# A change to a kernel

A Trainium2 kernel in Tile. Each change is traced through the code before it is run; then its result is given, and at the end why.

## The inputs

From the reference program:

~~~python
D_MODEL = 1024
BATCH = 1
SEQ = 512
DEPTH = 1
CHUNK = 64
D_MIX = D_MODEL
D_MLSTM = D_MIX // 2
N_MLSTM_HEADS = 4
DH_MLSTM = D_MLSTM // N_MLSTM_HEADS
CONV_W = 4
D_GMLP = D_MIX - D_MLSTM
N_GMLP_GROUPS = 8
DG_GMLP = D_GMLP // N_GMLP_GROUPS
GMLP_BLOCK = 128
D_IN = 4 * D_MLSTM + 2 * N_MLSTM_HEADS + 2 * D_GMLP
N_EXPERT_GROUPS = 4
EXPERTS_PER_GROUP = 8
N_EXPERTS = N_EXPERT_GROUPS * EXPERTS_PER_GROUP
TOP_K = 2
D_FF_EXPERT = 512
MOE_BLOCK = 128
EPS = 1e-6
DEPTH_2 = 2
N_MIXERS = 2
N_HGRN_LAYERS = (DEPTH_2 + 1) // 2
N_ATTN_LAYERS = DEPTH_2 // 2
HGRN_EXPAND = 128
HGRN_HEADS = D_MODEL // HGRN_EXPAND
HGRN_KEY_DIM = HGRN_EXPAND
HGRN_VAL_DIM = D_MODEL // HGRN_HEADS
HGRN_QK_WIDTH = HGRN_HEADS * HGRN_KEY_DIM
HGRN_V_WIDTH = HGRN_HEADS * HGRN_VAL_DIM
HGRN_IN_WIDTH = 2 * HGRN_QK_WIDTH + 2 * HGRN_V_WIDTH
HGRN_CHUNK = 64
ATTN_HEAD_DIM = 128
DILATED_GROUPS = ((128, 1), (512, 4), (2048, 16))
HEADS_PER_GROUP = 4
N_GROUPS = len(DILATED_GROUPS)
def setup_inputs(seed=0):
    out = dict(first_inputs(seed))
    for name, value in second_inputs(seed + 1).items():
        if name != "x":
            out[name + "_2"] = value
    return out
def setup_inputs(seed=0):
    import zlib
    import numpy as np
    out = dict(_drawn_inputs(seed))
    spreads = {}
    factors = {'b_igate': 64.0,
     'g_gmlp_v': 128.384,
     'b_spatial': 200.0,
     'b_router_group': 3.001,
     'b_router_expert': 3.042,
     'norm_mix_2': 3.174,
     'norm_ffn_2': 3.084,
     'hgrn_lb_logits_2': 2.816,
     'hgrn_out_norm_2': 4.092,
     'final_norm_2': 7.119}
    for name, (base, spread) in spreads.items():
        noise = np.random.default_rng([zlib.crc32(name.encode()), seed]).standard_normal(out[name].shape)
        drawn = base * np.exp(spread * noise) if base else spread * noise
        out[name] = __import__('jax').numpy.asarray(drawn.astype(out[name].dtype))
    for name, factor in factors.items():
        out[name] = (out[name] * factor).astype(out[name].dtype)
    return out
~~~

## The kernel

This version passes the check below. Parts that the changes do not touch are left out, as marked.

~~~python
from contextlib import ExitStack
import math
import numpy as np
import concourse.bass as bass
import concourse.tile as tile
from concourse import mybir
import concourse._compat as _compat
def _warn_once_fixed(msg, *args, **kwargs):
    pass
_compat.warn_once_per_call_stack = _warn_once_fixed
_compat.log.warn_once_per_call_stack = _warn_once_fixed
FT = mybir.dt.float32
FR = mybir.dt.float32r
BF = mybir.dt.bfloat16
I32 = mybir.dt.int32
AF = mybir.ActivationFunctionType
OP = mybir.AluOpType
AX = mybir.AxisListType
# ... lines 19 to 21 left out
MAGIC = float(0x5F3759DF)
def unit_list(ws):
    return [(w, u) for w in ws for u in range(2)]
class Kern:
    def __init__(s, tc, a):
        s.tc, s.nc, s.a = tc, tc.nc, a
        s.slot = 0
    def rsqrt(s, ss, scale, n, out=None):
        v, sm = s.nc.vector, s.small
        m = sm.tile([128, n], FT, name=f"rs_m{n}")
        v.tensor_scalar(m, ss, scale, EPS, op0=OP.mult, op1=OP.add)
        if out is None:
            y = sm.tile([128, n], FT, name=f"rs_y{n}")
        else:
            y = out
        v.tensor_scalar(y.bitcast(I32), m.bitcast(I32), -0.5, MAGIC, op0=OP.mult, op1=OP.add)
        v.tensor_scalar(m, m, -0.5, None, op0=OP.mult)
        t = sm.tile([128, n], FT, name=f"rs_t{n}")
        for _ in range(3):
            if n == 1:
                v.scalar_tensor_tensor(t, y, m, y, op0=OP.mult, op1=OP.mult)
            else:
                v.tensor_mul(t, y, y)
                v.tensor_mul(t, t, m)
            v.scalar_tensor_tensor(y, t, 1.5, y, op0=OP.add, op1=OP.mult)
        return y
    def evac_split(s, H, L, src, g=None):
        if g is None:
            s.nc.scalar.copy(H, src)
            s.nc.vector.tensor_sub(L, src, H.bitcast(FT))
        else:
            s.nc.scalar.activation(H, src, AF.Copy, scale=g)
            s.nc.vector.scalar_tensor_tensor(L, src, g, H.bitcast(FT), op0=OP.mult, op1=OP.subtract)
    def wload(s, src):
        tag = s.slots[s.slot % len(s.slots)]
        s.slot += 1
        if tag is None:
            w = []
            for i, nm in enumerate(("wH", "wL")):
                t = s.whl.tile([128, 1024], FR, name=nm)
                t = t.bitcast(FT)
                s.nc.sync.dma_start(t, src[:, i * 1024:(i + 1) * 1024])
# ... lines 64 to 67 left out
        s.nc.sync.dma_start(w, src)
        return w
    def wgain(s, src):
        pool, tag = s.slots[s.slot % len(s.slots)]
        s.slot += 1
        w = pool.tile([128, 2048], FT, name="raw", tag=tag, bufs=1)
        return s.row_bcast(w[:, 0:1024], src, 1024)
# ... lines 75 to 78 left out
    def wsplit(s, w, u, g=None):
        with s.tc.high_priority(offset=s.ahead):
            H = s.whl.tile([128, 1024], FR, name="wH")
            L = s.whl.tile([128, 1024], FR, name="wL")
            if g is None:
# ... lines 84 to 86 left out
                    s.evac_split(H[:, k * 512:(k + 1) * 512], L[:, k * 512:(k + 1) * 512],
                                 w[:, u * 1024 + k * 512:u * 1024 + (k + 1) * 512], g[:, k:k + 1])
        return H, L
    def split_x(s):
        H = s.xp.tile([128, 8, 512], FR, name="xH")
        L = s.xp.tile([128, 8, 512], FR, name="xL")
        return H, L
    def transpose_rows(s, h, i, x, halves=(0, 4)):
        nc = s.nc
        for k in halves:
            ps = s.ps.tile([128, 4, 128], FT, name="aux")
            for kk in range(4):
# ... lines 99 to 110 stand in the diff
            s.nc.tensor.transpose(ps[:, i], rc[:, i:i + 1].to_broadcast([128, 128]), s.ident)
        rb = pool.tile([128, 512], FT, name="rb")
        s.nc.scalar.copy(rb, ps.rearrange("p a b -> p (a b)"))
        return rb
    def norm_x(s, h):
        x = s.split_x()
        rc = s.small.tile([128, 4], FT, name="rc", bufs=2)
        with s.tc.high_priority(offset=400):
            for i in range(4):
                s.transpose_rows(h, i, x)
        for i in range(4):
            s.row_scales(h, rc, i)
        return x, rc
    def col(s, pool, src, n, name):
        t = pool.tile([128, n], FT, name=name)
        s.nc.scalar.dma_start(t, src)
        return t
    def dense(s, units, act, token_major, ks=None, blocks=False, g=None, order=None, pre=None):
        nc = s.nc
        out = []
        for _ in range(4):
            o = s.pm.tile([128, 512], FT, name="mm")
# ... lines 133 to 136 left out
        def split(ui):
            if ui not in W:
                w, u = units[ui]
                W[ui] = s.wsplit(w, u, None if g is None else g[:, 2 * ui:2 * ui + 2])
            return W[ui]
        seen = [0] * 4
        for k, j in order or [(k, j) for k in range(n) for j in range(4)]:
            H, L = split(k // 2)
            ka = k if ks is None else ks[k]
            c = (k % 2) * 512
            if token_major:
                js = j if blocks else slice(j * 128, (j + 1) * 128)
# ... lines 149 to 154 left out
            for p, (l, r) in enumerate(ops):
# ... lines 156 to 158 left out
    def add_h(s, h, i, n, o, rc=None):
        hs = h[:, i, n * 512:(n + 1) * 512]
        with s.tc.high_priority(offset=s.evac):
            if rc is None:
                s.nc.vector.tensor_add(hs, o, hs)
            else:
                s.nc.vector.scalar_tensor_tensor(hs, o, rc[:, i:i + 1], hs, op0=OP.mult, op1=OP.add)
    def out_rows(s, h, w, act, k0=0, rc=None):
# ... lines 167 to 169 left out
        for i in range(4):
            js = slice(i * 128, (i + 1) * 128)
            for n in range(2):
                o = s.pm.tile([128, 512], FT, name="mm")
                H, L = W[n]
                for k in range(2):
                    ws = slice(k * 512, (k + 1) * 512)
                    for p, (l, r) in enumerate(((aH, H), (aH, L), (aL, H))):
                        nc.tensor.matmul(o, l[:, k0 + k, js], r[:, ws], start=(k == 0 and p == 0), stop=(k == 1 and p == 2))
                s.add_h(h, i, n, o, rc)
    def out_half(s, h, n, w, act, ks, rc=None, tiles=False):
        order = [(k, i) for i in range(4) for k in range(4)] if tiles else None
# ... lines 182 to 193 stand in the diff
    def bcast(s, pool, src, n, tag="big", bufs=3):
        t = pool.tile([128, n], FT, name="bc", tag=tag, bufs=bufs)
        return s.row_bcast(t, src, n)
def mixer(s, h, later):
    nc, a, tc = s.nc, s.a, s.tc
    v = nc.vector
    cst = s.mx
    x = s.split_x()
    Wv = []
    for i in range(4):
        nc.sync.dma_start(h[:, i], a["x"][i * 128:(i + 1) * 128])
# ... lines 205 to 207 left out
    rc = s.small.tile([128, 4], FT, name="rc", bufs=2)
    for i in range(4):
        s.transpose_rows(h, i, x)
    for i in range(4):
        s.row_scales(h, rc, i)
# ... lines 213 to 225 left out
    sel = cst.tile([36, 4, 128], FR, name="sel")
    nc.gpsimd.dma_start(sel, a["sel36"])
    nc.gpsimd.affine_select(wsp, wsp, pattern=[[0, 8], [1, 128]], compare_op=OP.is_ge, fill=0.0, base=0,
# ... lines 229 to 232 left out
    o = s.dense(unit_list(Wv), x, True, g=g1, order=first)
    for i in range(4):
        nc.scalar.activation(va[:, i, :, 0:128], o[i].rearrange("p (h d) -> p h d", h=4), AF.Copy, scale=rc[:, i:i + 1])
    rb = s.spread(rc, cst)
# ... lines 237 to 239 left out
    for c in range(2):
        o = s.dense(unit_list([s.wload(a["w_in"][2 * c + 2 + i]) for i in range(2)]), x, False, g=g1)
        for j in range(4):
# ... lines 243 to 246 left out
            v.tensor_scalar(acc, xq[:, 3:515], cv[:, f, 3:4], None, op0=OP.mult)
            for i in range(3):
                v.scalar_tensor_tensor(acc, xq[:, i:i + 512], cv[:, f, i:i + 1], acc, op0=OP.mult, op1=OP.add)
            nc.scalar.activation(qk[:, f], acc, AF.Silu)
    later()
    wH = s.whl.tile([128, 8, 128], FR, name="wH")
    wL = s.whl.tile([128, 8, 128], FR, name="wL")
    for k in range(8):
        s.evac_split(wH[:, k], wL[:, k], wif[:, k], g1[:, k:k + 1])
    gp = s.pm.tile([128, 512], FT, name="mm")
    for k in range(8):
        for p, (l, r) in enumerate(((wH, x[0]), (wH, x[1]), (wL, x[0]))):
# ... lines 259 to 261 left out
    for b, dst in ((0, ir), (1, lf)):
        v.tensor_mul(dst, gp[32 * b:32 * b + 4], rb[32 * b:32 * b + 4])
        v.tensor_scalar(dst, dst, bif[0:4, b:b + 1], None, op0=OP.add)
    ab = s.wk.tile([4, 512], FT, name="row")
    v.tensor_scalar(ab, lf, 0.0, None, op0=OP.min)
    t = s.wk.tile([4, 512], FT, name="row")
    v.scalar_tensor_tensor(t, ab, 2.0, lf, op0=OP.mult, op1=OP.subtract)
# ... lines 269 to 272 left out
    v.tensor_tensor_scan(M, lf, ir, 0.0, op0=OP.add, op1=OP.max)
    ones = s.wk.tile([4, 512], FT, name="row")
# ... lines 275 to 277 left out
    for J in range(4):
        n = 512 - 128 * J
        r = s.wk.tile([4, 512], FT, name="rowA", tag="row")[:, :n]
        v.tensor_tensor_scan(r, ones[:, :n], lf[:, 128 * J:], 0.0, op0=OP.mult, op1=OP.add)
# ... lines 282 to 284 left out
        rs = cst.tile([36, n], FR, name=f"rowA{J}")
# ... lines 286 to 293 left out
    so = cst.tile([128, 4, 512], FT, name="so")
    o = s.dense(unit_list([s.wload(a["w_in"][6 + i]) for i in range(2)]), x, True, g=g1)
    for i in range(4):
        nc.scalar.activation(so[:, i], o[i], AF.Sigmoid, scale=rc[:, i:i + 1])
    z = so.rearrange("p i (h d) -> p i h d", h=4)
    nq = cst.tile([128, 4, 4], FT, name="nq")
    for hd in range(4):
        PT = []
        for J in range(4):
# ... lines 303 to 307 left out
            E = s.wk.tile([128, 512], FT, name="t2")
            nc.scalar.activation(E[:, :n], R[:, :n], AF.Exp, bias=colB[:, J, hd:hd + 1])
            nc.gpsimd.affine_select(E[:, 0:128], E[:, 0:128], pattern=[[1, 128]], compare_op=OP.is_ge, fill=0.0,
                                    base=0, channel_multiplier=-1)
            pt = s.wk.tile([128, n], FT, name=f"pt{J}")
            v.scalar_tensor_tensor(pt, S[:, :n], 128.0 ** -0.5, E[:, :n], op0=OP.mult, op1=OP.mult)
# ... lines 314 to 325 left out
    for i in range(4):
        nc.scalar.activation(vg[:, i], o[i], AF.Gelu_apprx_tanh, scale=rc[:, i:i + 1])
        sq = s.wk.tile([128, 512], FT, name="t2")
        nc.scalar.activation(sq, vg[:, i], AF.Square, accum_out=vss[:, i:i + 1])
    vr = s.rsqrt(vss, 1.0 / 512, 4)
    for i in range(4):
        v.scalar_tensor_tensor(vg[:, i], vg[:, i], vr[:, i:i + 1], gv, op0=OP.mult, op1=OP.mult)
    u = cst.tile([128, 4, 512], FT, name="u")
    o = s.dense(unit_list([s.wload(a["w_in"][10 + i]) for i in range(2)]), x, True, g=g1)
    for i in range(4):
        nc.scalar.activation(u[:, i], o[i], AF.Gelu_apprx_tanh, scale=rc[:, i:i + 1])
    aq = cst.tile([128, 4, 4], FT, name="aq")
    v.tensor_scalar(aq, nq, -1.0, None, op0=OP.mult)
# ... lines 339 to 342 left out
    zz = so
    for i in range(4):
        sq = s.wk.tile([128, 512], FT, name="t2")
        nc.scalar.activation(sq, zz[:, i], AF.Square)
        v.tensor_reduce(zss[:, i], sq.rearrange("p (g c) -> p g c", g=4), axis=AX.X, op=OP.add)
    v.tensor_mul(zss, zss, aq)
    v.tensor_mul(zss, zss, aq)
    zr = s.rsqrt(zss.rearrange("p a b -> p (a b)"), 1.0 / 128, 16)
    v.tensor_mul(zr, zr, aq.rearrange("p a b -> p (a b)"))
    for i in range(4):
        v.tensor_mul(z[:, i], z[:, i], zr[:, 4 * i:4 * i + 4, None].to_broadcast([128, 4, 128]))
    for g in range(8):
        gs = slice(g * 64, (g + 1) * 64)
        mx = s.ps.tile([128, 4, 64], FT, name="aux")
        nc.tensor.matmul(mx, wsp[:, g], vg[:, :, gs], start=True, stop=True)
        v.scalar_tensor_tensor(u[:, :, gs], mx, bs[:, g:g + 1], u[:, :, gs], op0=OP.add, op1=OP.mult)
    gss = cst.tile([128, 4, 8], FT, name="gss")
    for i in range(4):
        sq = s.wk.tile([128, 512], FT, name="t2")
        nc.scalar.activation(sq, u[:, i], AF.Square)
        v.tensor_reduce(gss[:, i], sq.rearrange("p (g c) -> p g c", g=8), axis=AX.X, op=OP.add)
    gr = s.rsqrt(gss.rearrange("p a b -> p (a b)"), 1.0 / 64, 32)
    for i in range(4):
        v.tensor_mul(u[:, i].rearrange("p (g c) -> p g c", g=8), u[:, i].rearrange("p (g c) -> p g c", g=8),
                     gr[:, 8 * i:8 * i + 8, None].to_broadcast([128, 8, 64]))
    def y_T(src, k0):
        for e in range(4):
            ps = s.ps.tile([128, 512], FT, name="aux")
            for i in range(4):
                nc.tensor.transpose(ps[:, i * 128:(i + 1) * 128], src[:, i, e * 128:(e + 1) * 128], s.ident)
# ... lines 373 to 381 left out
def pack_mixer(I):
# ... lines 383 to 386 left out
    order = [slice(1024, 1536), slice(0, 512), slice(512, 1024), slice(1536, 2048), slice(2568, 3080), slice(2056, 2568)]
    d = {}
    d["w_in"] = np.concatenate([half(o) for o in order])
# ... lines 390 to 395 left out
    d["g_y"] = c(np.concatenate([I["g_mlstm_out"][0], I["g_gmlp_out"][0]]).reshape(8, 128).T)
    d["g_gmlp_v"] = I["g_gmlp_v"][0]
    d["norm1_g"] = c(I["norm1_g"][0].reshape(8, 128).T)
    d["b_sp"] = c(I["b_spatial"][0].T)
# ... lines 400 to 407 left out
NE, CAP, NB = 32, 64, 16
def moe_tables(s):
# ... lines 410 to 413 left out
    brt = rt.tile([128, 36], FT, name="brt")
    nc.scalar.dma_start(brt, bass.AP(tensor=a["b_rt"].tensor, offset=a["b_rt"].offset, ap=[[0, 128], [1, 36]]))
    tab = rt.tile([128, 3, 128], FT, name="tab")
    nc.scalar.dma_start(tab, a["moe_tab"])
    io = rt.tile([128, 512], FT, name="io")
    nc.scalar.dma_start(io, a["iota512"])
    order = rt.tile([128, 2, 128], BF, name="order")
    nc.gpsimd.memset(order[:, 1], 1.0)
    nc.gpsimd.tensor_copy(order[:, 0], tab[:, 2])
    for k in range(8):
        v.tensor_scalar(wr[:, k], wr[:, k], g2[:, k:k + 1], None, op0=OP.mult)
    return g2, wr, brt, tab, io, order
# ... lines 426 to 432 stand in the diff
    def T(name, *shape, p=128, dt=FT):
        t = mo.tile([p, *shape], dt, name=name)
        return t
    rc = s.small.tile([128, 4], FT, name="rc", bufs=2)
    pa = s.pm.tile([128, 4, 36], FT, name="dn", bufs=4)
# ... lines 438 to 444 stand in the diff
                nc.tensor.transpose(ps[:, kk, :], h[:, i, (k + kk) * 128:(k + kk + 1) * 128], s.ident)
            if k == 0:
                nc.scalar.copy(xt[:, k:k + 4], ps)
            else:
                v.tensor_copy(xt[:, k:k + 4], ps)
        lt = s.ps.tile([36, 128], FT, name="aux")
        for k in range(8):
            nc.tensor.matmul(lt, wr[:, k], xt[:, k], start=(k == 0), stop=(k == 7))
        lc = wk.tile([36, 128], FT, name="lc", tag="sg", bufs=2)
        nc.scalar.copy(lc, lt)
        nc.tensor.transpose(pl[i][:, i], lc, s.ident[0:36, 0:36])
        s.row_scales(h, rc, i)
# ... lines 457 to 478 stand in the diff
        v.tensor_tensor(l.rearrange("p i (g e) -> p i g e", g=4),
                        lg[:, ts, 4:36].rearrange("p i (g e) -> p i g e", g=4),
                        pen[:, ts, :, None].to_broadcast([128, n, 4, 8]), op=OP.add)
        first_max(l, 32, row[:, 64:96], m1, E1, f1)
# ... lines 483 to 502 stand in the diff
        for j in range(i + 1):
            nc.tensor.matmul(pr[:, i], strict if j == i else ones, A[:, j], start=(j == 0), stop=(j == i))
# ... lines 505 to 525 stand in the diff
    pg = T("pg", 4)
    v.tensor_reduce(pg, eg, axis=AX.X, op=OP.add)
    v.reciprocal(pg, pg)
    wt = T("wt", 2, 4, 4)
    d = T("d", 4)
    v.tensor_sub(d, m2, m1)
    nc.scalar.activation(d, d, AF.Exp)
    q = T("q", 4)
    v.tensor_scalar(q, d, 1.0, None, op0=OP.add)
    v.reciprocal(q, q)
    v.tensor_mul(q, q, pg)
    v.memset(wt, 0.0)
# ... lines 538 to 540 left out
    v.tensor_copy(wt[:, 0, :, 2], rc)
    wp = T("wp", 2, 4, 2, 4, dt=FR)
    v.tensor_copy(wp[:, :, :, 0], wt)
    v.tensor_sub(wp[:, :, :, 1], wt, wp[:, :, :, 0].bitcast(FT))
    def overflow_slots():
        cn = rank[:, 4]
        nb = T("nb", 32)
        v.tensor_scalar(nb, cn, float(CAP), None, op0=OP.is_gt)
        for j in range(2, 512 // CAP):
            v.scalar_tensor_tensor(nb, cn, float(CAP * j), nb, op0=OP.is_gt, op1=OP.add)
        oe = T("oe", 32)
        v.tensor_tensor_scan(oe, io[:, 1:2].to_broadcast([128, 32]), nb, 0.0, op0=OP.mult, op1=OP.add)
        ob = T("ob", 32)
        v.tensor_sub(ob, oe, nb)
        c2 = T("c2", 32)
        v.tensor_sub(c2, ob, row[:, 32:64])
        v.tensor_scalar(c2, c2, float(CAP), float((NE - 1) * CAP), op0=OP.mult, op1=OP.add)
# ... lines 558 to 568 stand in the diff
        v.tensor_mul(b1, b1, b2)
        v.tensor_tensor(b1, b1, row[0:1, None, 32:64].to_broadcast([1, NB, 32]), op=OP.mult)
        ef = T("ef", NB, p=1)
        v.tensor_reduce(ef, b1, axis=AX.X, op=OP.add)
        ei = T("ei", NB + 1, p=1, dt=I32)
        v.tensor_copy(ei[:, 0:NB], ef)
        v.tensor_scalar(ei[:, NB:NB + 1], oe[0:1, 31:32], -1.0, 0.0, op0=OP.add, op1=OP.max)
        return rel, ei
    def gather(rel, nsl):
        o1 = wk.tile([128, 4, 256], FR, name="oh1", bufs=1)
        os = wk.tile([128, 4, 256], FR, name="ohs", bufs=1)
        for i in range(4):
            v.tensor_scalar(o1[:, i, :nsl], io[:, :nsl], rel[:, 0, i:i + 1], None, op0=OP.is_equal)
# ... lines 582 to 588 stand in the diff
            ps = s.ps.tile([128, 2, 256], FT, name="aux")
            for kk in range(2):
                n = 0
                ks = slice((k + kk) * 128, (k + kk + 1) * 128)
                for i in range(4):
                    for x in (xnH, xnL):
                        nc.tensor.matmul(ps[:, kk, :nsl], x[:, i, ks], os[:, i, :nsl], start=(n == 0), stop=(n == 7))
                        n += 1
                nc.scalar.activation(xg[:, k + kk, :nsl], ps[:, kk, :nsl], AF.Copy, scale=g2[:, k + kk:k + kk + 1])
        np_ = (nsl + 127) // 128
        m = min(nsl, 128)
        pa = s.ps.tile([128, 2, 2, 4], FT, name="aux")
        for p in range(np_):
            n = 0
            for r, o in enumerate((os, o1)):
                for i in range(4):
                    nc.tensor.matmul(pa[:m, p], o[:, i, p * 128:p * 128 + m], wp[:, r, i],
                                     start=(n == 0), stop=(n == 7))
                    n += 1
        ax = wk.tile([128, 2, 4], FT, name="ax", bufs=3)
        v.tensor_copy(ax[:m, :np_], pa[:m, :np_, 0])
        v.tensor_add(ax[:m, :np_], pa[:m, :np_, 1], ax[:m, :np_])
        return xg, ax
    def hidden(pg_, pu, ax, m):
        sg = wk.tile([128, 512], FT, name="sg", bufs=2)
        nc.scalar.activation(sg[:m], pg_, AF.Silu, scale=ax[:m, 2:3])
        v.scalar_tensor_tensor(sg[:m], pu, ax[:m, 2:3], sg[:m], op0=OP.mult, op1=OP.mult)
# ... lines 616 to 629 stand in the diff
            for k, r in enumerate((yH, yL)):
                nc.tensor.matmul(pc, ot[:m, i * 128:(i + 1) * 128], r[:m], start=(k == 0), stop=(k == 1))
            s.add_h(h, i, n, pc)
    def mlp(xg, c0, ax, W):
        pg_ = s.pm.tile([128, 512], FT, name="gu", bufs=2)
        pu = s.pm.tile([128, 512], FT, name="gu", bufs=2)
        for ps, w in ((pg_, 0), (pu, 1)):
            for k in range(8):
                for b, ww in enumerate(W):
                    nc.tensor.matmul(ps[64 * b:64 * b + 64], xg[:, k, c0 + 64 * b:c0 + 64 * b + 64],
                                     s.part(ww[w][k // 4], k % 4), start=(k == 0), stop=(k == 7))
        hT, ot = hidden(pg_, pu, ax, 128)
        y = []
        for n in range(2):
            pd = s.pm.tile([128, 512], FT, name="dn", bufs=4)
            for f in range(4):
                for b, ww in enumerate(W):
                    nc.tensor.matmul(pd[64 * b:64 * b + 64], hT[:, f, 64 * b:64 * b + 64], s.part(ww[2][n], f),
                                     start=(f == 0), stop=(f == 3))
            y.append(pd)
        for n in range(2):
            scatter(n, y[n], ax, ot, 128)
# ... lines 652 to 655 left out
    def mlp1(xg, ax, W):
        pg_ = s.pm.tile([128, 512], FT, name="gu", bufs=2)
        pu = s.pm.tile([128, 512], FT, name="gu", bufs=2)
        for ps, w in ((pg_, 0), (pu, 1)):
            for k in range(4):
                for b in range(2):
                    nc.tensor.matmul(ps[64 * b:64 * b + 64], xg[:, k + 4 * b, :CAP], s.part(W[w][b], k),
                                     start=(k == 0), stop=(k == 3))
        t = wk.tile([64, 2, 512], FT, name="fold", tag="oh1", bufs=1)
        hT, ot = hidden(fold(t[:, 0], pg_), fold(t[:, 1], pu), ax, CAP)
        for n in range(2):
            pd = s.pm.tile([128, 512], FT, name="dn", bufs=4)
            for f in range(2):
                for b in range(2):
                    nc.tensor.matmul(pd[64 * b:64 * b + 64], hT[:, f + 2 * b, :CAP], s.part(W[2][n], f + 2 * b),
                                     start=(f == 0), stop=(f == 1))
            scatter(n, fold(t[:, n], pd), ax, ot, CAP)
    def load_pair(p):
        W = [([None] * 2, [None] * 2, [None] * 2) for _ in range(2)]
        for w, nm in enumerate(("w_gate", "w_up", "w_down")):
            for hf in range(2):
                for b in range(2):
                    W[b][w][hf] = s.wload(a[nm][2 * p + b, hf])
        return W
    def rel_of(base):
        r = wk.tile([128, 2, 4], FT, name="rel", bufs=2)
        v.tensor_scalar(r, slot, -float(base), None, op0=OP.add)
        return r
    def load_one(e):
        W = ([None] * 2, [None] * 2, [None] * 2)
        for w, nm in enumerate(("w_gate", "w_up", "w_down")):
            for hf in range(2):
# ... lines 688 to 694 stand in the diff
        if g == 0:
            rel, ei = overflow_slots()
        if g == 4:
            xo, ao = gather(rel, CAP)
        if g < 7:
            cur = gather(rel_of(256 * (g + 1)), 256)
        mlp(xg, 128, ax[:, 1], load_pair(2 * g + 1))
        if g == 5:
            e0 = nc.values_load(ei[0:1, 0:1], engines=(ET.SP,), min_val=0, max_val=NE - 1,
                                skip_runtime_bounds_check_because=why)
            mlp1(xo, ao[:, 0], load_one(e0))
    early()
    s.slots = s.spare
    nrem = nc.values_load(ei[0:1, NB:NB + 1], min_val=0, max_val=NB - 1, skip_runtime_bounds_check_because=why)
    with tc.For_i(0, nrem, 1) as it:
        e = nc.values_load(ei[0:1, bass.ds(it + 1, 1)], engines=(ET.SP,), min_val=0, max_val=NE - 1,
                           skip_runtime_bounds_check_because=why)
        v.tensor_scalar(rel, rel, -float(CAP), None, op0=OP.add)
        W = load_one(e)
        xo, ao = gather(rel, CAP)
        mlp1(xo, ao[:, 0], W)
def pack_moe(I):
# ... lines 717 to 723 left out
    d["norm2_g"] = c(I["norm2_g"][0].reshape(8, 128).T)
# ... lines 725 to 735 left out
def ffn(s, h, gain, w_in, w_dn):
    nc, v = s.nc, s.nc.vector
    x, rc = s.norm_x(h)
    rb = s.spread(rc, s.hp)
    def up_chunk(c):
        H = s.hp.tile([128, 4, 512], FR, name="hidH", bufs=2)
        L = s.hp.tile([128, 4, 512], FR, name="hidL", bufs=2)
# ... lines 743 to 756 left out
    def down_chunk(c, hid):
        if c < 5:
            for n in range(2):
                s.out_half(h, n, s.wload(w_dn[2 * c + n]), hid, range(4), rc)
        else:
            s.out_rows(h, s.wload(w_dn[10]), hid, 0, rc)
    prev = None
    for c in range(6):
        cur = up_chunk(c)
        if prev is not None:
            down_chunk(c - 1, prev)
        prev = cur
    down_chunk(5, prev)
def between(s, h, gbc):
    x = s.split_x()
    with s.tc.high_priority(offset=400):
# ... lines 773 to 775 left out
    r1 = s.small.tile([128, 4], FT, name="rc", bufs=2)
    r2 = s.small.tile([128, 4], FT, name="rc", bufs=2)
    for i in range(4):
        s.row_scales(h, r1, i)
    for i in range(4):
        s.nc.vector.scalar_tensor_tensor(h[:, i], h[:, i], r1[:, i:i + 1], gbc, op0=OP.mult, op1=OP.mult)
        s.row_scales(h, r2, i)
    s.nc.vector.tensor_mul(r2, r2, r1)
    return x, r2
def hgrn(s, h, gain, x, rc):
    nc, v, a = s.nc, s.nc.vector, s.a
    cst, wk, hp = s.hc, s.wk, s.hp
    rb = s.spread(rc, cst)
# ... lines 789 to 793 left out
    v.tensor_sub(lt, lt, lm[:, None, :].to_broadcast([128, 3, 8]))
# ... lines 795 to 813 left out
    def features(u):
# ... lines 815 to 819 left out
        for j in range(2):
            col = slice(2 * u + j, 2 * u + j + 1)
            b = hp.tile([128, 512], FT, name="b", bufs=4)
            with s.tc.high_priority(offset=s.evac):
# ... lines 824 to 827 left out
            v.tensor_scalar(kt, kt, oml[:, col], 1e-37, op0=OP.mult, op1=OP.max)
            hd.append([None, kt, None, b])
        for j in range(2):
            q = hp.tile([128, 512], FT, name="qs", bufs=4)
            with s.tc.high_priority(offset=s.evac):
# ... lines 833 to 835 left out
        for j in range(2):
            col = slice(2 * u + j, 2 * u + j + 1)
# ... lines 838 to 840 left out
            v.tensor_tensor_scan(b, cm, t, 0.0, op0=OP.mult, op1=OP.add)
# ... lines 842 to 846 left out
    def values(u):
# ... lines 848 to 850 left out
        for i in range(4):
            nc.scalar.activation(vt[:, i], o[i][:, 0:256], AF.Copy, scale=rc[:, i:i + 1])
        for i in range(4):
            nc.scalar.activation(gs[:, i], o[i][:, 256:512], AF.Silu, scale=rc[:, i:i + 1])
        return vt, gs
    def scores(q, k, ck, b):
        A = hp.tile([128, 4, 64], FT, name="A", bufs=4)
        B = hp.tile([128, 4, 64], FT, name="B", bufs=4)
        def products(ps, kk, qq):
            for c in range(4):
                for p in range(2):
                    cs = slice(c * 128 + 64 * p, c * 128 + 64 * p + 64)
                    nc.tensor.matmul(ps[64 * p:64 * p + 64, c], kk[:, cs], qq[:, cs], start=True, stop=True)
        ps = s.ps.tile([128, 4, 64], FT, name="aux")
        products(ps, k, q)
        v.tensor_mul(A, ps, dg[:, None, :].to_broadcast([128, 4, 64]))
        for lv, w in enumerate((1, 2, 4, 8, 16, 32, 64)):
# ... lines 868 to 871 left out
            r = V(b)[:, :, 0, w - 1:w].to_broadcast([128, n, w])
# ... lines 873 to 877 left out
            if w < 64:
                products(ps, D, D)
                v.copy_predicated(A, lvm[:, lv, None, :].to_broadcast([128, 4, 64]), ps)
# ... lines 881 to 887 left out
        eT = s.small.tile([128, 2], FT, name="eT")
        nc.scalar.activation(eT, b3[:, 1:3, 127], AF.Exp)
        K = wk.tile([128, 6, 128], FT, name="K", bufs=1)
        v.tensor_tensor(K[:, 0:3], b3[:, 0:3, 127:128].to_broadcast([128, 3, 128]),
                        ck[:, 0:384].rearrange("p (c t) -> p c t", c=3), op=OP.add)
# ... lines 893 to 908 left out
    def read(j, ABC, vt, gs, yT):
        A, B, C = ABC
        hs = slice(j * 128, (j + 1) * 128)
        po = s.ps.tile([128, 4, 128], FT, name="aux")
        for I in range(4):
            cross = blocks.get(I, ())
            for n, (J, p) in enumerate(cross):
# ... lines 916 to 921 left out
        sq = s.junk.tile([128, 4, 128], BF, name="sq", tag="junk")
        ss = s.small.tile([128, 4], FT, name="ss4")
        for i in range(4):
            nc.scalar.activation(sq[:, i], po[:, i], AF.Square, accum_out=ss[:, i:i + 1])
        r = s.rsqrt(ss, 1.0 / 128, 4)
        v.tensor_mul(y, y, r[:, :, None].to_broadcast([128, 4, 128]))
# ... lines 928 to 934 left out
    for u in range(4):
# ... lines 936 to 940 left out
        yT = hp.tile([128, 2, 512], FR, name="hyH", bufs=2), hp.tile([128, 2, 512], FR, name="hyL", bufs=2)
# ... lines 942 to 946 left out
def attn(s, h, gain, x, rc):
    nc, v, a = s.nc, s.nc.vector, s.a
    cst, wk, hp = s.hc, s.wk, s.hp
    sc = 128.0 ** -0.5
    rb = s.spread(rc, cst)
    cs = cst.tile([128, 2, 512], FT, name="cs")
    nc.scalar.dma_start(cs, a["rope"])
    am = cst.tile([128, 4, 128], FT, name="am")
    nc.scalar.dma_start(am, a["attn_mask"])
    sel = cst.tile([36, 4, 128], FR, name="sel")
    nc.gpsimd.dma_start(sel, a["sel36"])
    for i in range(2):
        v.tensor_mul(cs[:, i], cs[:, i], rb)
# ... lines 960 to 964 left out
    def rope(ps, dst):
# ... lines 966 to 968 left out
        v.tensor_mul(dst, ps, cs[:, 0])
        v.tensor_mul(t, t, cs[:, 1])
        v.tensor_add(dst, dst, t)
# ... lines 972 to 974 left out
    for g in range(3):
        qk = []
        for kind in range(2):
            i0 = (kind * 3 + g) * 2
            o = s.dense(unit_list([s.wload(a["attn_w"][i0 + i]) for i in range(2)]), x, False, g=gain)
            for j in range(4):
                t = hp.tile([128, 512], FT, name="qk", tag="s2", bufs=s.s2)
                with s.tc.high_priority(offset=100):
                    rope(o[j], t)
                qk.append(t)
        for j in range(4):
# ... lines 986 to 988 left out
            if g == 0:
                for n0 in (0, 2):
# ... lines 991 to 998 left out
                    else:
                        v.tensor_tensor(S[:, 2:4], ps, am[:, None, 0:2].to_broadcast([128, 2, 2, 128]), op=OP.add)
            else:
# ... lines 1002 to 1006 left out
                m = am[:, 1 if g == 1 else 2, None, :].to_broadcast([128, 4, 128])
                v.tensor_tensor(S[:, :, 0], ps, m, op=OP.add)
            if g == 0:
                v.tensor_reduce(mx[:, g, 0:1, j], S[:, 0:1, 1], axis=AX.X, op=OP.max)
                v.tensor_reduce(mx[:, g, 1:4, j], S[:, 1:4].rearrange("p n a b -> p n (a b)"), axis=AX.X, op=OP.max)
            else:
                v.tensor_reduce(mx[:, g, :, j], S[:, :, 0], axis=AX.X, op=OP.max)
            nm = s.small.tile([128, 4], FT, name="nm")
            v.tensor_scalar(nm, mx[:, g, :, j], -sc, None, op0=OP.mult)
            for n in range(4):
                a0 = nk - 1 if n == 0 else 0
                nc.scalar.activation(S[:, n, a0:], S[:, n, a0:], AF.Exp, bias=nm[:, n:n + 1], scale=sc,
                                     accum_out=ls[:, g, n, j:j + 1])
# ... lines 1020 to 1028 left out
    for st, src in (("m", mx), ("l", ls)):
        for g in range(3):
            ps = s.ps.tile([128, 512], FT, name="aux")
            for n in range(4):
                nc.tensor.transpose(ps[0:4, n * 128:(n + 1) * 128], src[:, g, n], s.ident)
            t = hp.tile([4, 512], FT, name="row", tag="s2", bufs=s.s2)
# ... lines 1035 to 1049 left out
    for g in range(3):
        v.tensor_mul(rows["m", g], rows["m", g], M)
        t = hp.tile([36, 512], FR, name="row", tag="s2", bufs=s.s2)
# ... lines 1053 to 1056 left out
    for g in range(3):
        i0 = (6 + g) * 2
        xx = x if g == 0 else tuple(t.rearrange("p k (u r) -> p k r u", r=4) for t in x)
        o = s.dense(unit_list([s.wload(a["attn_w"][i0 + i]) for i in range(2)]), xx, True, blocks=(g > 0), g=gain)
        vt = []
        for i in range(4):
            t = hp.tile([128, 512], FT, name="vt", tag="s2", bufs=s.s2)
            nc.scalar.activation(t, o[i], AF.Copy, scale=(rc if g == 0 else rp)[:, i:i + 1])
            vt.append(t)
        V.append(vt)
    for g in range(3):
# ... lines 1068 to 1070 left out
        elif g == 2:
            oT = hp.tile([128, 4, 512], FR, name="oH"), hp.tile([128, 4, 512], FR, name="oL")
        g0 = 4 if g == 1 else 0
        for j in range(4):
            pb = s.ps.tile([128, 512], FT, name="aux")
            nc.tensor.matmul(pb, sel[:, j], rows["w", g], start=True, stop=True)
            bc = wk.tile([128, 512], FT, name="t2", bufs=s.t2)
            nc.scalar.copy(bc, pb)
            po = s.ps.tile([128, 4, 128], FT, name="aux")
            js = slice(j * 128, (j + 1) * 128)
# ... lines 1081 to 1095 left out
def pack_blk2(I):
# ... lines 1097 to 1131 left out
    for i, w in enumerate((1, 2, 4, 8, 16, 32)):
# ... lines 1133 to 1150 left out
def build(tc, a, out):
    s, nc = Kern(tc, a), tc.nc
    s.ahead = 300
    s.logits_first = 400
    s.evac = 100
    with ExitStack() as top:
        def pool(c, name, bufs=1, **kw):
            return c.enter_context(tc.tile_pool(name=name, bufs=bufs, reuse_waits="tile", **kw))
        cst = pool(top, "cst")
        s.small = pool(top, "small", 3)
        s.junk = pool(top, "junk")
# ... lines 1162 to 1170 left out
            nc.vector.tensor_mul(gn[:, 0], gn[:, 0], gn[:, 4])
            return moe_tables(s)
        with ExitStack() as c1:
            s.rt = pool(c1, "rt")
            with ExitStack() as c:
                s.slots = own
                s.xp, s.wk, s.mx = pool(c, "xp1"), pool(c, "wk1", 2), pool(c, "mx")
                s.pm, s.ps = pool(c, "pm1", 5, space=PSUM), pool(c, "ps1", 3, space=PSUM)
                rt = []
                mixer(s, h, lambda: rt.append(tables()))
            with ExitStack() as c:
                more = pool(c, "raw2", side="right")
# ... lines 1183 to 1189 stand in the diff
                    s.slot = 0
                    s.first = [s.wload(a["hgrn_w"][i]) for i in range(2)]
                    s.gbc = s.wgain(a["final_g"])
                    s.ahead = 0
                    s.pre = {i: s.wsplit(*unit_list(s.first)[i], gn[:, 0, 2 * i:2 * i + 2]) for i in range(3)}
                    s.ahead = 300
                moe(s, h, rt[0], early)
        s.slots = own
        s.slot = 0
        with ExitStack() as c:
            s.xp = pool(c, "xp3")
            s.pm, s.ps = pool(c, "pm3", 5, space=PSUM), pool(c, "ps3", 3, space=PSUM)
            s.t2, s.s2 = 5, 28
            for l, mixing in enumerate((hgrn, attn)):
                with ExitStack() as cc:
                    s.hp, s.hc, s.wk = pool(cc, f"hp{l}"), pool(cc, f"hc{l}"), pool(cc, f"wk{l}", 2)
                    x, rc = between(s, h, s.gbc) if l == 0 else s.norm_x(h)
                    mixing(s, h, gn[:, 2 * l], x, rc)
                with ExitStack() as cc:
                    s.hp = pool(cc, f"hf{l}")
                    if l == 1:
                        gs = pool(cc, "fn")
                        gbc = s.bcast(gs, a["final_norm"], 1024, bufs=1)
                    ffn(s, h, gn[:, 2 * l + 1], a[f"ffn_w{l}"], a[f"ffn_d{l}"])
                    if l == 1:
# ... lines 1215 to 1222 stand in the diff
    d.update(pack_mixer(I))
    d.update(pack_moe(I))
    d.update(pack_blk2(I))
    return d
def kernel(**inputs):
    import concourse.bacc as bacc
    from concourse.bass_utils import run_bass_kernel_spmd
    nc = bacc.Bacc("TRN2", target_bir_lowering=False, num_devices=1)
    arrays, args = {}, {}
    for name, x in pack(inputs).items():
        x = np.ascontiguousarray(x)
# ... lines 1234 to 1240 left out
~~~

## The check

Each version is built for the chip and then run in the instruction-level simulator with its race detector on. The run must end, and the outputs must be finite and agree with the reference within bounds. A version can fail by a data race, a semaphore race, a deadlock, NaN or inf, wrong values, a read of memory that it has not written, or a refusal by the build. The simulator fills memory that was never written with NaN and refuses most reads of bytes that still belong to an earlier tile. Tile gives a tile its slot at its first write; tiles of one tag take their slots in the order in which the code first writes them, while other ready work may be reordered; a deadlock over slots is found when the kernel is built.

## Change 1, to the kernel above

~~~diff
--- before.py
+++ after.py
@@ -99,12 +99,13 @@
                 nc.tensor.transpose(ps[:, kk, :], h[:, i, (k + kk) * 128:(k + kk + 1) * 128], s.ident)
             sl = (slice(None), slice(k, k + 4), slice(i * 128, (i + 1) * 128))
             s.evac_split(x[0][sl], x[1][sl], ps)
-    def row_scales(s, h, rc, i):
+    def row_scales(s, h, rc, i, c=None):
         nc = s.nc
+        c = i if c is None else c
         sq = s.junk.tile([128, 1024], BF, name="junk")
         ss = s.small.tile([128, 1], FT, name="ss")
         nc.scalar.activation(sq, h[:, i], AF.Square, accum_out=ss)
-        s.rsqrt(ss, 1.0 / 1024, 1, out=rc[:, i:i + 1])
+        s.rsqrt(ss, 1.0 / 1024, 1, out=rc[:, c:c + 1])
     def spread(s, rc, pool):
         ps = s.ps.tile([128, 4, 128], FT, name="aux")
         for i in range(4):
@@ -182,12 +183,6 @@
         o = s.dense(unit_list([w]), act, True, ks=ks, order=order)
         for i in range(4):
             s.add_h(h, i, n, o[i], rc)
-    def row_norm(s, dst, src, gbc):
-        sq = s.junk.tile([128, 1024], BF, name="junk")
-        ss = s.small.tile([128, 1], FT, name="ss")
-        s.nc.scalar.activation(sq, src, AF.Square, accum_out=ss)
-        r = s.rsqrt(ss, 1.0 / 1024, 1)
-        s.nc.vector.scalar_tensor_tensor(dst, src, r, gbc, op0=OP.mult, op1=OP.mult)
     def row_bcast(s, t, src, n):
         s.nc.scalar.dma_start(t, bass.AP(tensor=src.tensor, offset=src.offset, ap=[[0, 128], [1, n]]))
         return t
@@ -426,7 +421,7 @@
 def moe(s, h, tables, early):
     nc, a, tc = s.nc, s.a, s.tc
     v = nc.vector
-    mo, wk = s.mo, s.wk
+    mo, wk, late = s.mo, s.wk, s.late
     g2, wr, brt, tab, io, order = tables
     row, ids = tab[:, 0], tab[:, 1, 0:4]
     strict, ones = order[:, 0], order[:, 1]
@@ -438,7 +433,7 @@
     pb = s.pm.tile([128, 4, 36], FT, name="dn", bufs=4)
     pl = [pa, pa, pa, pb]
     def logits(i):
-        xt = wk.tile([128, 8, 128], FT, name="xt", tag="xg", bufs=2)
+        xt = wk.tile([128, 8, 128], FT, name="xt", tag=("oh1", "ohs")[i % 2], bufs=1)
         for k in (0, 4):
             ps = s.ps.tile([128, 4, 128], FT, name="aux")
             for kk in range(4):
@@ -457,22 +452,27 @@
     lg, pen, l1 = T("lg", 4, 36), T("pen", 4, 4), T("l1", 4, 32)
     A = T("A", 4, 32, dt=BF)
     gm, og, gf = T("gm", 4), T("ge", 4, 4), T("gf", 4)
-    m1, E1, f1 = T("m1", 4), T("E1", 4, 32), T("f1", 4)
-    m2, E2, f2 = T("m2", 4), T("E2", 4, 32), T("f2", 4)
+    E = T("E", 2, 4, 32)
+    m1, E1, f1 = T("m1", 4), E[:, 0], T("f1", 4)
+    m2, E2, f2 = T("m2", 4), E[:, 1], T("f2", 4)
     gl = lg[:, :, 0:4]
     def choose(i0, n):
         ts = slice(i0, i0 + n)
         def wide(x, k):
             return x[:, ts, None].to_broadcast([128, n, k])
+        def mix(dst, x, c, k, t, op0, op1):
+            if n == 1:
+                v.scalar_tensor_tensor(dst[:, 0], x[:, 0], c[:, ts], t, op0=op0, op1=op1)
+            else:
+                v.tensor_tensor(dst, x, wide(c, k), op=op0)
+                v.tensor_tensor(dst, dst, t[:, None, :].to_broadcast([128, n, k]), op=op1)
         def first_max(x, k, order, m, e, f):
             e = e[:, ts]
             v.tensor_reduce(m[:, ts], x, axis=AX.X, op=OP.max)
-            v.tensor_tensor(e, x, wide(m, k), op=OP.is_equal)
-            v.tensor_tensor(e, e, order[:, None, :].to_broadcast([128, n, k]), op=OP.mult)
+            mix(e, x, m, k, order, OP.is_equal, OP.mult)
             v.tensor_reduce(f[:, ts], e, axis=AX.X, op=OP.max)
             v.tensor_tensor(e, e, wide(f, k), op=OP.is_equal)
-        v.tensor_tensor(lg[:, ts], pl[i0][:, ts], wide(rc, 36), op=OP.mult)
-        v.tensor_tensor(lg[:, ts], lg[:, ts], brt[:, None, :].to_broadcast([128, n, 36]), op=OP.add)
+        mix(lg[:, ts], pl[i0][:, ts], rc, 36, brt, OP.mult, OP.add)
         first_max(gl[:, ts], 4, row[:, 96:100], gm, og, gf)
         v.tensor_scalar(pen[:, ts], og[:, ts], -1.0, 1e30, op0=OP.add, op1=OP.mult)
         l = l1[:, ts]
@@ -483,20 +483,27 @@
         v.scalar_tensor_tensor(l, E1[:, ts], -2e30, l, op0=OP.mult, op1=OP.add)
         first_max(l, 32, row[:, 64:96], m2, E2, f2)
         v.tensor_add(A[:, ts], E1[:, ts], E2[:, ts])
-    with tc.high_priority(offset=s.logits_first):
-        for i in range(4):
-            logits(i)
-    choose(0, 3)
-    choose(3, 1)
     xnH = mo.tile([128, 4, 1024], FR, name="xnH")
     xnL = mo.tile([128, 4, 1024], FR, name="xnL")
-    for i in range(4):
+    def halves(i):
         nc.scalar.copy(xnH[:, i], h[:, i])
         nc.gpsimd.tensor_sub(xnL[:, i], h[:, i], xnH[:, i].bitcast(FT))
     def warm(n):
         pw = s.pm.tile([128, 512], FT, name="gu", bufs=2)
         for i in range(n):
-            nc.tensor.matmul(pw, xnH[:, 3, 0:128], xnH[:, 3, 0:512], start=True, stop=True)
+            nc.tensor.matmul(pw, xnH[:, 2, 0:128], xnH[:, 2, 0:512], start=True, stop=True)
+    with tc.high_priority(offset=s.logits_first):
+        for i in range(4):
+            logits(i)
+            if i < 3:
+                halves(i)
+            if i == 2 - 1:
+                choose(0, 2)
+            if i == 4 - 1:
+                choose(2, 4 - 2)
+    if 4 < 4:
+        choose(4, 4 - 4)
+    halves(3)
     warm(24)
     pr = s.ps.tile([128, 5, 32], FT, name="aux")
     for i in range(4):
@@ -505,21 +512,20 @@
     for j in range(4):
         nc.tensor.matmul(pr[:, 4], ones, A[:, j], start=(j == 0), stop=(j == 3))
     warm(12)
+    def pick(name, x):
+        q = wk.tile([128, 2, 4, 32], FT, name="pq", bufs=1)
+        v.tensor_mul(q, E, x)
+        t = T(name, 2, 4)
+        v.tensor_reduce(t, q, axis=AX.X, op=OP.add)
+        return t
+    base = pick("base", row[:, None, None, 0:32].to_broadcast([128, 2, 4, 32]))
+    slot = pick("slot", pr[:, None, 0:4].to_broadcast([128, 2, 4, 32]))
+    over = T("over", 2, 4)
+    v.tensor_scalar(over, slot, float(CAP), float(2 * NE * CAP), op0=OP.is_ge, op1=OP.mult)
+    v.tensor_add(over, over, base)
+    v.tensor_add(slot, slot, over)
     rank = T("rank", 5, 32)
     v.tensor_copy(rank, pr)
-    over = T("over", 4, 32)
-    v.tensor_scalar(over, rank[:, 0:4], float(CAP), float(2 * NE * CAP), op0=OP.is_ge, op1=OP.mult)
-    sl = T("sl", 4, 32)
-    v.tensor_tensor(sl, rank[:, 0:4], row[:, None, 0:32].to_broadcast([128, 4, 32]), op=OP.add)
-    v.tensor_add(over, over, sl)
-    def pick(name, x):
-        t = T(name, 2, 4)
-        for r, e in enumerate((E1, E2)):
-            q = T(name + "q", 4, 32)
-            v.tensor_mul(q, e, x)
-            v.tensor_reduce(t[:, r], q, axis=AX.X, op=OP.add)
-        return t
-    slot = pick("slot", over)
     eg = T("eg", 4, 4)
     v.tensor_sub(eg, gl, gm[:, :, None].to_broadcast([128, 4, 4]))
     nc.scalar.activation(eg, eg, AF.Exp)
@@ -558,11 +564,12 @@
         so = T("so", 4, 32)
         v.scalar_tensor_tensor(so, rank[:, 0:4], float(CAP), c2[:, None, :].to_broadcast([128, 4, 32]),
                                op0=OP.is_ge, op1=OP.mult)
-        v.tensor_add(so, so, sl)
-        rel = pick("relo", so)
+        v.tensor_add(so, so, rank[:, 0:4])
+        rel = pick("relo", so[:, None].to_broadcast([128, 2, 4, 32]))
+        v.tensor_add(rel, rel, base)
         v.tensor_scalar(rel, rel, -float(NE * CAP), None, op0=OP.add)
-        b1 = wk.tile([1, NB, 32], FT, name="b1", tag="ot", bufs=2)
-        b2 = wk.tile([1, NB, 32], FT, name="b2", tag="ot", bufs=2)
+        b1 = late.tile([1, NB, 32], FT, name="b1", tag="ot", bufs=2)
+        b2 = late.tile([1, NB, 32], FT, name="b2", tag="ot", bufs=2)
         bb = row[0:1, 100:100 + NB, None].to_broadcast([1, NB, 32])
         v.tensor_tensor(b1, ob[0:1, None, :].to_broadcast([1, NB, 32]), bb, op=OP.is_le)
         v.tensor_tensor(b2, oe[0:1, None, :].to_broadcast([1, NB, 32]), bb, op=OP.is_gt)
@@ -582,7 +589,7 @@
             v.scalar_tensor_tensor(os[:, i, :nsl], io[:, :nsl], rel[:, 1, i:i + 1], o1[:, i, :nsl].bitcast(FT),
                                    op0=OP.is_equal, op1=OP.add)
         if nsl == 256:
-            xg = wk.tile([128, 8, 256], FT, name="xg", bufs=2)
+            xg = late.tile([128, 8, 256], FT, name="xg", bufs=2)
         else:
             xg = wk.tile([128, 8, nsl], FT, name="xo", bufs=1)
         for k in range(0, 8, 2):
@@ -616,14 +623,14 @@
         pt = s.ps.tile([128, 4, 128], FT, name="aux")
         for f in range(4):
             nc.tensor.transpose(pt[:, f, :m], sg[:m, f * 128:(f + 1) * 128], s.ident[:m, :m])
-        hT = wk.tile([128, 4, 128], FT, name="hT", bufs=2)
+        hT = late.tile([128, 4, 128], FT, name="hT", bufs=2)
         nc.scalar.copy(hT[:, :, :m], pt[:, :, :m])
-        ot = wk.tile([128, 512], FR, name="ot", bufs=2)
+        ot = late.tile([128, 512], FR, name="ot", bufs=2)
         v.tensor_scalar(ot[:m], io[:m], ax[:m, 1:2], None, op0=OP.is_equal)
         return hT, ot
     def scatter(n, y, ax, ot, m):
-        yH = wk.tile([128, 512], FR, name="yH", tag="yH", bufs=2)
-        yL = wk.tile([128, 512], FR, name="yL", tag="yL", bufs=2)
+        yH = late.tile([128, 512], FR, name="yH", tag="yH", bufs=2)
+        yL = late.tile([128, 512], FR, name="yL", tag="yL", bufs=2)
         s.evac_split(yH[:m], yL[:m], y, ax[:m, 0:1])
         for i in range(4):
             pc = s.pm.tile([128, 512], FT, name="dn", bufs=4)
@@ -688,7 +695,7 @@
                 W[w][hf] = s.wload(a[nm][bass.ds(e, 1), hf].rearrange("a p n -> p (a n)"))
         return W
     why = "sums of one-hots over the experts"
-    cur = gather(rel_of(0), 256)
+    cur = gather(slot, 256)
     for g in range(8):
         xg, ax = cur
         mlp(xg, 0, ax[:, 0], load_pair(2 * g))
@@ -1183,7 +1190,7 @@
                 s.spare = [(more, f"m{i}") for i in range(6)]
                 s.slots = own + s.spare + [None] * 3
                 s.slot = 0
-                s.mo, s.wk = pool(c, "mo"), pool(c, "wk2", 2)
+                s.late, s.mo, s.wk = pool(c, "late", 2), pool(c, "mo"), pool(c, "wk2", 2)
                 s.pm, s.ps = pool(c, "pm2", space=PSUM), pool(c, "ps2", 2, space=PSUM)
                 def early():
                     s.slots = own
@@ -1215,8 +1222,13 @@
                         with tc.high_priority(offset=400):
                             for i in range(4):
                                 o = gs.tile([128, 1024], FT, name="o", bufs=4)
-                                s.row_norm(o, h[:, i], gbc)
-                                nc.sync.dma_start(out[i * 128:(i + 1) * 128], o)
+                                r = s.small.tile([128, 1], FT, name="r1")
+                                s.row_scales(h, r, i, 0)
+                                for n in range(2 if i == 3 else 1):
+                                    cs = slice(n * 512, (n + 1) * 512) if i == 3 else slice(0, 1024)
+                                    nc.vector.scalar_tensor_tensor(o[:, cs], h[:, i, cs], r, gbc[:, cs], op0=OP.mult,
+                                                                   op1=OP.mult)
+                                    nc.sync.dma_start(out[i * 128:(i + 1) * 128, cs], o[:, cs])
 def pack(inputs):
     I = {k: np.asarray(v) for k, v in inputs.items()}
     d = {"x": np.ascontiguousarray(I["x"][0]), "ident": np.eye(128, dtype=np.float32)}
~~~

### Trace

1. Hunks in order.
- `row_scales` gains `c`, the output column (default `i`).
- `row_norm` is removed.
- `moe` takes `late` from `s.late`.
- `xt` moves from tag "xg" to "oh1"/"ohs", bufs=1. The context line above it keeps `pl = [pa, pa, pa, pb]`.
- `E` holds both one-hots, and `mix` replaces pairs of ops.
- `choose(0, 3)`/`choose(3, 1)` become `choose(0, 2)`/`choose(2, 2)` inside the logits loop. `halves` is interleaved there, and `warm` reads row 2.
- Slots are now picked through `base` and `slot`, and `rank` is copied later.
- The overflow path uses `rank` plus `base`.
- `b1`, `b2`, `xg`, `hT`, `ot`, `yH`, `yL` move to pool `late`.
- `gather(slot, 256)` replaces `gather(rel_of(0), 256)`.
- The build opens `late`, and the final norm uses `row_scales` and stores row block 3 in two halves.

2. `row_scales(h, r, i, 0)`: does the column fit? `r` is [128, 1] and `c` = 0, so `rc[:, 0:1]` is the whole tile. For older calls `c` is None and becomes `i`. Inside `rsqrt` with n = 1, `y` is written by the magic-number op before any read. The removed `row_norm` has one printed caller, in the last hunk, and that caller is replaced.

3. `xt` slots: size of the shared tag? `xt` is 8*128*4 = 4096 bytes; `o1` and `os` are 4*256*4 = 4096. Trips i = 0, 1, 2, 3 take oh1, ohs, oh1, ohs. Trip 2's first write waits for trip 0's eight matmuls reading `xt[:, k]`, which depend on nothing later. `gather` takes both tags after the fourth `xt`. No cycle results.

4. Logits loop: which PSUM bytes are written? `pa` and `pb` are separate [128, 4, 36] tiles of tag "dn", bufs=4. The writer is `nc.tensor.transpose(pl[i][:, i], lc, s.ident[0:36, 0:36])`.
- i = 0 writes `pa[:, 0]`, columns 0 to 35.
- i = 1 writes `pa[:, 1]`, columns 36 to 71.
- i = 2 writes `pa[:, 2]`, columns 72 to 107.
- i = 3 picks `pl[3]`, which is `pb`, and writes `pb[:, 3]`, columns 108 to 143 of `pb`.
Nothing printed writes `pa[:, 3]`.

5. Which bytes does `choose` read? The reader is `mix(lg[:, ts], pl[i0][:, ts], rc, 36, brt, OP.mult, OP.add)`. After i = 1, `choose(0, 2)` has `ts` = 0:2 and `pl[0]` = `pa`; both columns are written. After i = 3, `choose(2, 4 - 2)` has i0 = 2, n = 2, `ts` = 2:4 and `pl[2]` = `pa`. It runs `v.tensor_tensor(dst, x, wide(c, k), op=op0)` over `pa[:, 2:4]`, that is columns 72 to 143 of `pa`.

6. Could `pa[:, 3]` have been filled some other way? The old calls, `choose(0, 3)` on `pa[:, 0:3]` and `choose(3, 1)` on `pb[:, 3:4]`, matched the list exactly. The new split is 2 + 2 while the list is still 3 + 1. The fp32 transpose writes only its 36 columns; the Trainium skill's PSUM page says a first matmul clears status bits over a bank, not data, so the neighbouring columns gain no value from it. The bank may hold bytes of the mixer's PSUM tiles, but those are another tile's data. The read therefore covers 36 fp32 per partition that this tile never wrote.

7. Does anything divert control? `if i == 4 - 1` is true at i = 3, and `if 4 < 4` is false, so this is the only path for rows 384 to 511. `pb` is never read. The finding holds on every schedule: `choose(2, 2)` reads unwritten PSUM.

8. `mix` operands: one PSUM tensor plus SBUF `rc` on the first op, all SBUF on the second. The VectorE limit of one PSUM tensor input is kept. With n always 2 the n == 1 branch is unused.

9. `halves` and `warm`: rows 0 to 2 of `xnH` are copied inside the loop and row 3 after it, all before `gather` reads them. `warm(24)` reads row 2, written at trip 2. `halves` reads `h` before any `add_h` in `moe`. GpSimd touches only SBUF here.

10. Is the slot algebra preserved? `q = E * x` is [128, 2, 4, 32], reduced over experts to [128, 2, 4]. `slot` first holds the chosen rank; `over` is 4096 when rank is at least 64, plus `base`; the sum is rank + base + 4096 on overflow. The old code picked that same sum through a one-hot. `pr[:, None, 0:4]` is the only PSUM input of its multiply. In the overflow path `so` plus `rank`, picked, then plus `base` gives the old picked `so` plus `sl` value, and `rank` is copied before `overflow_slots` is called. `gather` only reads `slot`, so later `rel_of` calls see it intact.

11. `pq` has bufs=1: the second `pick` waits for the first reduction, which is ahead of it on VectorE. That closes.

12. Pool `late`: its tags leave `wk`, both at two buffers, so the space moves rather than grows. `late` is opened before `moe` runs. All uses of "ot" agree on the pool and on bufs=2, and `b1` is 16*32*4 = 2048 bytes, equal to `ot`.

13. The last store: for i = 3, n = 0 and 1 cover columns 0:512 and 512:1024; other rows take 0:1024 once. Each half is written before its DMA. `r` is written by `row_scales` before use.

14. Weighing: one fault, certain on every schedule. `choose(2, 2)` multiplies `pa[:, 2:4]` by `rc` while row block 3's logits sit in `pb[:, 3]`. Any NaN or bad routing would come after that read. The forecast is a refused or NaN-filled read of never-written PSUM bytes, before the experts run.

Verdict before the run: it reads memory that it has not written, or goes out of bounds (chance of passing: 3 in 100).

### Result

The version read memory that it had not written, or went out of bounds.

~~~text
RuntimeError: Attempt to read data for psum tensor dn_1896 (id: 108) accessed memory that's potentially conflicting with
  - mm_1811 (line 133, 
~~~

## Trying a fix

Steps 4 to 6 found this fault. `dn_1896` is `pa`; the conflicting `mm_1811` is a mixer tile whose bytes still lie under the unwritten `pa[:, 3]`. The message is cut after line 133, given for `mm_1811`. Rows 2 and 3 must share `pb`, keeping the new 2 + 2 split.

~~~diff
--- before.py
+++ after.py
@@ -432,5 +432,5 @@
     pa = s.pm.tile([128, 4, 36], FT, name="dn", bufs=4)
     pb = s.pm.tile([128, 4, 36], FT, name="dn", bufs=4)
-    pl = [pa, pa, pa, pb]
+    pl = [pa, pa, pb, pb]
     def logits(i):
         xt = wk.tile([128, 8, 128], FT, name="xt", tag=("oh1", "ohs")[i % 2], bufs=1)
~~~

Logits 2 and 3 now write `pb[:, 2]` and `pb[:, 3]`, exactly what `choose(2, 2)` reads; `choose(0, 2)` reads only the two written columns of `pa`. Both tiles already exist, so no PSUM space is added. The remaining risk is a fault that the early stop hid, in the new slot arithmetic. Step 10 supports that part, so passing is likely. Chance of passing: 90 in 100.

The patched version passed the check.

The run confirms that logits 2 and 3 in `pb` give `choose(2, 2)` only written columns; the patched version was not run on a chip. The try's "must share `pb`" is too strict: rows 2 and 3 need one tile that `choose(2, 2)` reads, and by the printed code `pa` for both would also give it only written columns (not run). The patch cures the fault and gives up nothing of the change: the 2 + 2 split, the interleaved `halves` and the two "dn" tiles all stay. The printed lines show no second place to mend. The other hunks passed together, and no run tested one alone.

## Why change 1 failed

The deciding rule, that the simulator refuses most reads of bytes that still belong to an earlier tile, comes from the check. Before the change, `choose(0, 3)` and `choose(3, 1)` matched the 3 + 1 list, so each batch read only columns that its own trips had written.

A chip would be harmed too: by the code, row block 3's logits would come from leftover PSUM data, so its routing would be garbage (not run).

The trace in hindsight. The forecast was right. Steps 4 to 6 decided it and hold. Step 6's remark that the bank may hold bytes of the mixer's PSUM tiles is borne out by the message; step 6 left open which earlier tile that is, and the message names `mm_1811`, though it is cut after that. No second fault was named; the patched version passed, which supports the closures of steps 8 to 13 in the simulator.

To carry over. When a change regroups a loop's rows into new batches, check that every table mapping a row to its tile still puts all the rows of a batch in the tile which that batch reads, by listing the columns each trip writes against the slice each batch reads.
